# A change to a kernel

A Trainium2 kernel in raw Bass. Each change is traced through the code before it is run; then its result is given, and at the end why.

## The inputs

From the reference program:

~~~python
D_MODEL = 2048
BATCH = 1
SEQ = 256
DEPTH = 1
N_BRANCH = 4
MIX_W = D_MODEL // 4
POOL_GROUPS = 4
POOL_WINDOWS = (2, 4, 8, 16)
POOL_GC = MIX_W // POOL_GROUPS
POOL_OUT = D_MODEL // POOL_GROUPS
CONF_W = MIX_W
CONF_KERNEL = 31
SC_W = MIX_W
SC_KERNEL = 3
FN_GROUPS = 4
FN_GC = MIX_W // FN_GROUPS
OFF_A = 0
OFF_B = OFF_A + MIX_W
OFF_C = OFF_B + 2 * CONF_W
OFF_D = OFF_C + 3 * SC_W
OFF_G = OFF_D + MIX_W
N_IN = OFF_G + N_BRANCH * D_MODEL
N_GROUPS = 4
EXPERTS_PER_GROUP = 8
N_EXPERTS = N_GROUPS * EXPERTS_PER_GROUP
TOP_K = 2
D_EXPERT = D_MODEL // 4
EXPERT_BLOCK = 128
EPS = 1e-6
kernel_name = "hybrid_pool_conformer_shortconv_fnet_hmoe_adaln"
_drawn_inputs = setup_inputs
def setup_inputs(seed: int = 0) -> dict:
    key = jax.random.key(seed)
    ks = iter(jax.random.split(key, 32))
    L, D = DEPTH, D_MODEL
    def nrm(shape, scale):
        return jax.random.normal(next(ks), shape, jnp.float32) * scale
    return {
        "x": nrm((BATCH, SEQ, D), 1.0),
        "c": nrm((BATCH, D), 1.0),
        "ada_w": nrm((L, D, 6 * D), 0.5 * D ** -0.5),
        "ada_b": nrm((L, 6 * D), 0.01),
        "norm1_g": 1.0 + nrm((L, D), 0.02),
        "w_in": nrm((L, D, N_IN), D ** -0.5),
        "pool_w": nrm((L, POOL_GROUPS, POOL_GC, POOL_OUT), POOL_GC ** -0.5),
        "pool_scale": 1.0 + nrm((L, D), 0.02),
        "conf_dw_w": nrm((L, CONF_KERNEL, CONF_W), CONF_KERNEL ** -0.5),
        "conf_dw_b": nrm((L, CONF_W), 0.01),
        "conf_ln_g": 1.0 + nrm((L, CONF_W), 0.02),
        "conf_ln_b": nrm((L, CONF_W), 0.01),
        "conf_w_out": nrm((L, CONF_W, D), CONF_W ** -0.5),
        "sc_conv_w": nrm((L, SC_KERNEL, SC_W), SC_KERNEL ** -0.5),
        "sc_w_out": nrm((L, SC_W, D), SC_W ** -0.5),
        "fnet_w_out": nrm((L, MIX_W, D), MIX_W ** -0.5),
        "w_o": nrm((L, D, D), D ** -0.5),
        "norm2_g": 1.0 + nrm((L, D), 0.02),
        "rg_w": nrm((L, D, N_GROUPS), D ** -0.5),
        "rg_b": nrm((L, N_GROUPS), 0.01),
        "re_w": nrm((L, D, N_EXPERTS), D ** -0.5),
        "re_b": nrm((L, N_EXPERTS), 0.01),
        "exp_w1": nrm((L, N_EXPERTS, D, D_EXPERT), D ** -0.5),
        "exp_w3": nrm((L, N_EXPERTS, D, D_EXPERT), D ** -0.5),
        "exp_w2": nrm((L, N_EXPERTS, D_EXPERT, D), D_EXPERT ** -0.5),
        "final_g": 1.0 + nrm((D,), 0.02),
    }
def setup_inputs(seed=0):
    import zlib
    import numpy as np
    out = dict(_drawn_inputs(seed))
    spreads = {}
    factors = {'pool_scale': 16.62,
     'conf_dw_b': 8.0,
     'conf_ln_g': 21.099,
     'conf_ln_b': 34.809,
     'rg_b': 22.033,
     're_b': 30.777,
     'final_g': 7.459,
     'norm2_g': 4.314}
    for name, (base, spread) in spreads.items():
        noise = np.random.default_rng([zlib.crc32(name.encode()), seed]).standard_normal(out[name].shape)
        drawn = base * np.exp(spread * noise) if base else spread * noise
        out[name] = __import__('jax').numpy.asarray(drawn.astype(out[name].dtype))
    for name, factor in factors.items():
        out[name] = (out[name] * factor).astype(out[name].dtype)
    return out
~~~

## The kernel

This version passes the check below. Parts that the changes do not touch are left out, as marked.

~~~python
from contextlib import ExitStack
import concourse.bass as bass
from concourse import mybir
F32 = mybir.dt.float32
F32R = mybir.dt.float32r
BF16 = mybir.dt.bfloat16
I32 = mybir.dt.int32
ALU = mybir.AluOpType
ACT = mybir.ActivationFunctionType
AX_X = mybir.AxisListType.X
P = 128
D = 2048
S = 256
KT = D // P
TT = S // P
MIX = D // 4
MT = MIX // P
N_BRANCH = 4
# ... lines 19 to 21 left out
FT = F // P
# ... lines 23 to 26 left out
SLOT = 4096
N_SLOT = 7
W_SLOTS = 4
BW = 4
ADA = 5
H_HI = 6
AHEAD = 3
# ... lines 34 to 49 left out
SH1, SC1, GT1, SH2, SC2, GT2 = range(6)
# ... lines 51 to 54 left out
def build(nc, x, c, ada_w, ada_b, norm1_g, w_in, pool_w, pool_scale, conf_dw_w, conf_dw_b, conf_ln_g,
          conf_ln_b, branch_w, sc_conv_w, w_o, norm2_g, rg_w, rg_b, re_w, re_b, exp_w1, exp_w3,
          exp_w2, final_g, keep_consts, mix_consts, iota_const, out):
    with ExitStack() as ctx:
        def sb(name, shape, dt=F32):
            return ctx.enter_context(nc.sbuf_tensor(name, shape, dt))
        def sem(name):
            return ctx.enter_context(nc.semaphore(name))
        base = (nc.sbuf_base + 31) // 32 * 32
        ring = sb("ring", [P, N_SLOT, SLOT])
        r_h = sb("r_h", [P, KT * S])
        r_b = sb("r_b", [P, KT * S])
        r_m = sb("r_m", [P, 4096 + 2048 + 2176 + 2048])
# ... lines 68 to 72 left out
        scale2 = sb("scale2", [P, KT])
        ccol = sb("ccol", [P, KT])
        stat = sb("stat", [P, 32])
        def slot(s):
            return ring[:, s, :]
        hT = r_h[:, :].rearrange("p (c t) -> p c t", c=KT)
        x1 = r_h[:, :].rearrange("p (t d) -> p t d", t=TT)
        brT = r_b[:, :].rearrange("p (b c t) -> p b c t", b=N_BRANCH, c=MT)
        xn2 = r_b[:, :].rearrange("p (t d) -> p t d", t=TT)
        mergedT = r_m[:, 0:4096].rearrange("p (c t) -> p c t", c=KT)
# ... lines 83 to 94 stand in the diff
        YS = r_m[:, 0:KT * PADDED].rearrange("p (c j) -> p c j", c=KT)
# ... lines 96 to 101 stand in the diff
        def at(name, shape, dt, offset):
            return nc.alloc_sbuf_tensor_at(name, shape, dt, offset=base + offset)
        def chunk(s):
            return ring[:, s // 2, (s % 2) * 2048:(s % 2 + 1) * 2048]
        h_hi = at("h_hi", [P, KT, S], F32R, H_HI * SLOT * 4)
        h_lo = at("h_lo", [P, KT, S], F32R, N_SLOT * SLOT * 4)
# ... lines 108 to 113 stand in the diff
        w_hi = [hi_a[:, 0, :], hi_a[:, 1, :], hi_b[:, 0, :], hi_b[:, 1, :]]
        w_lo = [lo_a[:, 0, :], lo_a[:, 1, :], lo_b[:, 0, :], lo_b[:, 1, :]]
        xe = at("xe", [P, KT, 2 * NWIN], F32R, 81920)
        xparts = at("xparts", [P, 3, TT, D], BF16, 90112)
# ... lines 118 to 120 left out
        hid = r_c[:, 1664:2176].rearrange("p (f n) -> p f n", f=FT)
        xs = r_c[:, 2176:2688].rearrange("p (c n) -> p c n", c=HALF)
        h_sb = [r_m[:, e0:e0 + 512], r_c[:, 2688:3200]]
# ... lines 124 to 128 left out
        ident, ones, tri = keep[:, 0:128], keep[:, 128:256], keep[:, 256:384]
# ... lines 130 to 132 left out
        lg = sb("lg", [P, TT, 36])
        lrow = sb("lrow", [1, 36])
# ... lines 135 to 146 left out
        ps = ctx.enter_context(nc.psum_tensor("ps", [P, 8, 512], F32))
# ... lines 148 to 155 left out
        w_in_sem = [sem(f"w_in_sem{i}") for i in range(W_SLOTS)]
        w_used = sem("w_used")
        h_split = sem("h_split")
        h_parts = sem("h_parts")
# ... lines 160 to 165 stand in the diff
        xn_ready = sem("xn_ready")
        xT_done = sem("xT_done")
        xT_saved = sem("xT_saved")
        summed = sem("summed")
        mod_ready = sem("mod_ready")
        h_ready = sem("h_ready")
        unit_saved = sem("unit_saved")
        y_done = sem("y_done")
        y_saved = sem("y_saved")
# ... lines 175 to 187 left out
        diag_ready = sem("diag_ready")
        row_done = sem("row_done")
        row_saved = sem("row_saved")
        x_again = sem("x_again")
        iota_in = sem("iota_in")
        wo_done = sem("wo_done")
        x1_ready = sem("x1_ready")
# ... lines 195 to 200 stand in the diff
        mask_ready = sem("mask_ready")
        pos_done = sem("pos_done")
        cnt_ready = sem("cnt_ready")
        start_done = sem("start_done")
# ... lines 205 to 234 left out
        comb_done = sem("comb_done")
        x2_ready = sem("x2_ready")
        sq_done = sem("sq_done")
# ... lines 238 to 247 left out
        br_v = branch_w.rearrange("b (k p) n -> b p k n", p=P)
# ... lines 249 to 254 left out
        N_UNIT = len(UNIT_COLS)
        G0 = 2 * N_UNIT
        ADA0 = 16
        WO0 = G0 + N_BRANCH * 8
        UNITS = N_UNIT + 16
        def u_bank(n):
            return 4 * (n % 2)
        def y_bank(n):
            return 4 * (n % 2) + 2
        block = ctx.enter_context(nc.Block())
        @block.sync
        def _(sp):
            def load_ada(v, k, s, done):
                sp.dma_start(slot(s).rearrange("p (k n) -> p k n", k=2),
                             ada_v[:, 2 * k:2 * k + 2, bass.ds(v * D, D)]).then_inc(done, 16)
            def load_w(q, half, first):
                sp.dma_start(slot(q % W_SLOTS).rearrange("p (k n) -> p k n", k=8),
                             win_v[:, 8 * half:8 * half + 8, bass.ds(first, MIX)]
                             ).then_inc(w_in_sem[q % W_SLOTS], 16)
# ... lines 274 to 283 left out
            for q in range(G0):
                if q == 3:
                    sp.wait_ge(acc_step, 2 * (13))
                if q >= W_SLOTS:
                    sp.wait_ge(w_used, q - W_SLOTS + 1)
# ... lines 289 to 291 left out
            def gate_w(g, x):
                q = G0 + x
                if isinstance(g, int) and x < W_SLOTS and g == 0:
                    sp.wait_ge(w_used, q - W_SLOTS + 1)
                else:
                    sp.wait_ge(g_used, 4 * (x - W_SLOTS + 1) + 32 * g)
# ... lines 298 to 308 left out
            for j in range(4):
                gate_w(0, 2 * j + 2)
                ada_tiles(SC2, 4 * j, 2, 64)
                if j == 0:
                    sp.dma_start(slot(BW)[:, 0:2048].rearrange("p (q n) -> p q n", q=4),
                                 pool_w.rearrange("q c n -> c q n")).then_inc(bw_in, 16)
                gate_w(0, 2 * j + 3)
# ... lines 316 to 326 stand in the diff
                    if not last:
                        for i in range(2):
                            sp.wait_ge(acc_step, 80 + 2 * j + i - 1 + 8 * (g - 1))
# ... lines 330 to 335 stand in the diff
            for n in range(8):
                if n == 2:
# ... lines 338 to 351 stand in the diff
                for m, w in enumerate((e1_v, e3_v)):
                    sp.dma_start(chunk(c % 4)[:, m * 1024:(m + 1) * 1024].rearrange("p (k n) -> p k n", k=2),
                                 w[bass.ds(e, 1), :, 2 * c:2 * c + 2, :].rearrange("e p k n -> (e p) k n")
                                 ).then_inc(w13_in[c % 4], 16)
            def load_w2(e, q):
                sp.dma_start(chunk(4 + q).rearrange("p (f n) -> p f n", f=FT),
                             e2_v[bass.ds(e, 1), :, :, q * MIX:(q + 1) * MIX].rearrange("e p f n -> (e p) f n")
                             ).then_inc(w2_in[q], 16)
            for s in (2, 3, 0, 1):
# ... lines 361 to 367 stand in the diff
                    else:
                        load_w2(0, 2 * (s - 2) + h)
            sp.wait_ge(table_ready, 1)
            n_pass = sp.value_load(ntab[0:1, 0:1], min_val=NE, max_val=MAXPASS)
# ... lines 372 to 390 left out
            sp.dma_start(fgrow, final_g.rearrange("(o d) -> o d", o=1).broadcast_to([P, D])).then_inc(fg_in, 16)
            for t in range(TT):
                sp.wait_ge(fin_ready, t + 1)
                sp.dma_start(out_v[:, t, :], slot(2)[:, t * D:(t + 1) * D]).then_inc(out_done, 16)
            sp.wait_ge(out_done, 32)
        @block.gpsimd
        def _(pool):
            pool.dma_start(r_c[:, :], mix_consts).then_inc(mixc_in, 16)
            flat = "p t d -> p (t d)"
            for i in range(2):
# ... lines 401 to 404 left out
                nc.gpsimd.tensor_tensor(dst, r_b[:, :], xparts[:, i, :, :].rearrange(flat),
                                        ALU.subtract).then_inc(parts_sub, 1)
        @block.tensor
        def _(pe):
            mm = nc.tensor.matmul
# ... lines 410 to 414 left out
            nc.tensor.transpose(ps[:, 7, 320:336], crow, ident[0:KT, 0:KT]).then_inc(cols_t, 1)
# ... lines 416 to 431 left out
            pe.wait_ge(mod_ready, 1)
            sum_ada(SC1, 2)
            def unit_T(n, loaded):
                u = tiles(u_bank(n))
                for half in range(2):
                    q = (2 * n + half) % W_SLOTS
                    pe.wait_ge(w_in_sem[q], loaded)
# ... lines 439 to 446 left out
                    last.then_inc(w_used, 1)
            def unit_N(n, loaded):
                for half in range(2):
                    q = (2 * n + half) % W_SLOTS
                    pe.wait_ge(w_in_sem[q], loaded)
# ... lines 452 to 457 left out
                    last.then_inc(w_used, 1)
            pe.wait_ge(mod_ready, 2)
            for n in range(5):
                if n >= 2:
                    pe.wait_ge(unit_saved, n - 1)
# ... lines 463 to 475 left out
            for n in (5, 6):
                pe.wait_ge(unit_saved, n - 1)
                unit_N(n, 16 * (n // 2 + 1))
            pe.wait_ge(unit_saved, 6)
            pe.wait_ge(ln_step, 2)
            pe.wait_ge(mod_ready, 3)
# ... lines 482 to 488 left out
            pe.wait_ge(unit_saved, 7)
# ... lines 490 to 506 left out
            def gate_unit(g, j):
                u = tiles(u_bank(N_UNIT + j))
                for i in range(GATE_PIECES):
                    pe.wait_ge(g_lo_done, 8 * j + i + 1 + 32 * g)
                    hi = g_hi[i % 4]
                    lo = g_lo[:, (G0 + 2 * j + i // 4) % W_SLOTS, (i % 4) * 1024:(i % 4 + 1) * 1024]
# ... lines 513 to 524 left out
                    last.then_inc(g_used, 1)
            pw = slot(BW)[:, 0:2048].rearrange("p (q n) -> p q n", q=4)
            bw = slot(BW).rearrange("p (k n) -> p k n", k=4)
            for j in range(4):
# ... lines 529 to 531 left out
                elif j >= 2:
                    pe.wait_ge(unit_saved, n - 1)
                gate_unit(0, j)
                if j == 0:
                    pe.wait_ge(bw_in, 16)
                    pe.wait_ge(pool_ready, 1)
                    sum_ada(3, y_bank(n))
                    pe.wait_ge(mod_ready, 4)
                if j >= 2:
                    pe.wait_ge(y_saved, j - 1)
# ... lines 542 to 544 left out
                last.then_inc(y_done, 1)
            pe.wait_ge(y_saved, 3)
            pe.wait_ge(acc_step, 80)
            for k in range(KT):
                last = mm(ps[:, 6, k:k + 1], acc[:, k * P:(k + 1) * P], ones[:, 0:1], start=True, stop=True)
            last.then_inc(summed, 1)
            def branch_gate(g):
                for j in range(4):
# ... lines 553 to 558 stand in the diff
                    if j == 0:
                        pe.wait_ge(mod_ready, 5)
                    last = gate_y(n, MT, lambda k, f: bw[:, k, (j % 2) * MIX + f * P:(j % 2) * MIX + (f + 1) * P],
                                  lambda k: r_b[:, bass.ds(g * MT * S + k * S, S)])
                    last.then_inc(y_done, 1)
            with pe.Fori(1, N_BRANCH - 1) as g:
                branch_gate(g)
            pe.wait_ge(y_saved, 11)
            pe.wait_ge(acc_step, 96)
            for k in range(KT):
                last = mm(ps[:, 6, k:k + 1], acc[:, k * P:(k + 1) * P], ones[:, 0:1], start=True, stop=True)
# ... lines 570 to 599 stand in the diff
            for b in range(8):
                for k in (2 * b, 2 * b + 1):
                    for t in range(TT):
# ... lines 603 to 616 stand in the diff
            mm(ps[:, 1, 32:64], ones, mall[:, 0, :], start=True, stop=False)
            mm(ps[:, 1, 32:64], tri, mall[:, 1, :], start=False, stop=True)
            mm(ps[0:32, 2, 0:P], mall[:, 0, :], ones, start=True, stop=False)
            mm(ps[0:32, 2, 0:P], mall[:, 1, :], ones, start=False, stop=True).then_inc(pos_done, 1)
            pe.wait_ge(cnt_ready, 1)
            mm(ps[:, 3, 0:32], ct[:, 0, :], tri[0:32, 0:32], start=True, stop=True)
            mm(ps[0:32, 3, 32:33], tri[0:32, 0:32], ct[:, 0, 0:1], start=True, stop=True)
            mm(ps[0:32, 3, 33:34], tri[0:32, 0:32], ct[:, 1, 0:1], start=True, stop=True).then_inc(start_done, 1)
# ... lines 625 to 627 left out
            mm(ps[0:1, 2, 128:129], ones[0:32, 0:1], ct[:, 1, 0:1], start=True, stop=True).then_inc(pass_done, 1)
# ... lines 629 to 708 left out
            for t in range(TT):
# ... lines 710 to 714 left out
                for n in range(4):
# ... lines 716 to 718 left out
                    last.then_inc(comb_done, 1)
        @block.scalar
        def _(act):
            A = nc.scalar.activation
# ... lines 723 to 739 left out
            for t in range(TT):
                last = A(r_b[:, t * D:(t + 1) * D], x_in[:, t, :], ACT.Square, accum_out=stat[:, t:t + 1])
                last.then_inc(sq_done, 1)
            act.wait_ge(inv_ready, 1)
            A(stat[:, 2:4], stat[:, 2:4], ACT.Sqrt).then_inc(root_done, 1)
            act.wait_ge(root_done, 1)
            for t in range(TT):
                A(x_in[:, t, :], x_in[:, t, :], ACT.Copy, scale=stat[:, 2 + t:3 + t]).then_inc(xn_ready, 1)
            for b in range(8):
                act.wait_ge(xT_done, b + 1)
                A(r_h[:, b * 512:(b + 1) * 512], ps[:, b, :], ACT.Copy).then_inc(xT_saved, 1)
            act.wait_ge(mod_ready, 2)
# ... lines 752 to 756 left out
            act.wait_ge(w_used, 2 * (1))
            A(tmp[0], ps[:, 0:2, :], ACT.Sigmoid).then_inc(unit_saved, 1)
            act.wait_ge(w_used, 2 * (3))
            act.wait_ge(unit_saved, 2)
            A(tmp[0], ps[:, 0:2, :], ACT.Copy).then_inc(unit_saved, 1)
            act.wait_ge(conv_done, 2)
            act.wait_ge(sc_done, 1)
            A(pq[:, :, 0:S], brT[:, 1, :, :], ACT.Square).then_inc(ln_step, 1)
            act.wait_ge(inv_ready, 2)
            A(tmp[1][:, 0:S], tmp[1][:, 0:S], ACT.Sqrt).then_inc(root_done, 1)
# ... lines 767 to 770 left out
            act.wait_ge(w_used, 2 * (6))
            act.wait_ge(unit_saved, 5)
            A(tmp[0], ps[:, 4:6, :], ACT.Copy).then_inc(unit_saved, 1)
            act.wait_ge(w_used, 2 * (7))
            A(tmp[1], ps[:, 0:2, :], ACT.Copy).then_inc(unit_saved, 1)
            act.wait_ge(acc_step, 64)
            A(h_hi[:, :, :], hT, ACT.Copy).then_inc(h_split, 1)
            for q in range(4):
                act.wait_ge(dft_done, q + 1)
                act.wait_ge(ln_sum, 2)
                A(pq[:, q, :], ps[:, (2, 3, 6, 7)[q], :], ACT.Copy).then_inc(dft_saved, 1)
            act.wait_ge(pool_done, 1)
            A(r_b[:, 0:1024], ps[:, 0:2, :], ACT.Copy).then_inc(pool_ready, 1)
            act.wait_ge(dft_done, 5)
            A(r_b[:, 3072:4096], ps[:, 2:4, :], ACT.Copy).then_inc(dft_saved, 1)
            def gate(g, last):
                for j in range(4):
# ... lines 788 to 794 stand in the diff
                    A(tmp[n % 2], ps[:, u_bank(n):u_bank(n) + 2, :], ACT.Sigmoid).then_inc(unit_saved, 1)
            def gate_high(g, x):
                q = G0 + x // 4
                if x % 4 == 0:
                    act.wait_ge(w_in_sem[q % W_SLOTS], 16 * (q // W_SLOTS + 1) + 32 * g)
                if not (isinstance(g, int) and 32 * g + x < 4):
# ... lines 801 to 815 stand in the diff
                A(junk, x1[:, t, :], ACT.Square, accum_out=stat[:, 4 + t:5 + t]).then_inc(sq_done, 1)
            for t in range(TT):
                r = stat[:, 6 + t:7 + t]
                act.wait_ge(inv_ready, 3 + t)
                A(r, r, ACT.Sqrt).then_inc(root_done, 1)
                act.wait_ge(root_done, 3 + t)
                A(xn2[:, t, :], x1[:, t, :], ACT.Copy, scale=stat[:, 6 + t:7 + t]).then_inc(xn2_ready, 1)
            act.wait_ge(xn2_ready, 2)
            act.wait_ge(x1_ready, 8)
            A(xparts[:, 0, :, :], xn2, ACT.Copy).then_inc(parts_act, 1)
            for b in range(0, 8, 2):
                act.wait_ge(h2_t, b + 1)
                for k in (2 * b, 2 * b + 1):
                    A(h2T[:, k, :], tiles(b, 1)[:, k % 2, :], ACT.Identity, bias=mod[:, SH2, k:k + 1],
                      scale=scale2[:, k:k + 1]).then_inc(h2_ready, 1)
            act.wait_ge(r_ask, 1)
            A(r8[:, :, 1, 0:4], r8[:, :, 0, 0:4], ACT.Exp).then_inc(r_exp, 1)
            act.wait_ge(r_ask, 2)
            A(rs[:, 8, :], rs[:, 7, :], ACT.Exp).then_inc(r_exp, 1)
            act.wait_ge(parts_sub, 1)
            A(xparts[:, 1, :, :].rearrange("p t d -> p (t d)"), remain[:, :], ACT.Copy).then_inc(parts_act, 1)
            act.wait_ge(table_ready, 1)
            A(sel_e, sel[:, :, 0:NWIN], ACT.Copy).then_inc(sel_ready, 1)
            for half in range(2):
                act.wait_ge(xs_ready, half + 1)
                A(xe[:, half * HALF:(half + 1) * HALF, 0:NWIN], xs, ACT.Copy).then_inc(xhi_done, 1)
            act.wait_ge(selw_t, 1)
            A(wT[:, :, :], tiles(4), ACT.Copy).then_inc(wT_ready, 1)
            def xe_high(p, half):
                act.wait_ge(xs_ready, 2 * p + half + 1)
                A(xe[:, half * HALF:(half + 1) * HALF, 0:NWIN], xs, ACT.Copy).then_inc(xhi_done, 1)
            def select(p):
                off = act.value_load(otab[0:1, bass.ds(p + 2, 1)], min_val=0, max_val=PAIRS)
                act.wait_ge(gathered, 2 * p + 2)
                A(sel_e, sel[:, :, bass.ds(off, NWIN)], ACT.Copy).then_inc(sel_ready, 1)
            def silu(p):
                act.wait_ge(turned, p)
                A(silu_sb, ps[:, 1, 0:FT * NWIN], ACT.Silu).then_inc(silu_done, 1)
            def pieces(p, later):
# ... lines 855 to 869 left out
                A(h_sb[0], ps[:, 2, :], ACT.Copy).then_inc(h1_saved, 1)
# ... lines 871 to 878 left out
            for i in range(4):
                b = 4 * (i % 2)
                act.wait_ge(yT_done, i + 1)
                A(yn[:, i, 0:1024], ps[:, b:b + 2, :], ACT.Copy).then_inc(yT_savedA, 1)
            for t in range(TT):
                for n in range(4):
                    act.wait_ge(x2_ready, 4 * t + n + 1)
                    if t:
                        act.wait_ge(sq_done, 4 + n + 1)
                    A(squares[:, n * MIX:(n + 1) * MIX], x1[:, t, n * MIX:(n + 1) * MIX], ACT.Square,
                      accum_out=stat[:, 8 + 4 * t + n:9 + 4 * t + n]).then_inc(sq_done, 1)
                act.wait_ge(inv_ready, 5 + t)
                A(stat[:, 16 + t:17 + t], stat[:, 16 + t:17 + t], ACT.Sqrt).then_inc(root_done, 1)
        @block.vector
        def _(v):
            V = nc.vector
            steps = [0]
            def step(ins):
                steps[0] += 1
                ins.then_inc(chain_v, 1)
                v.wait_ge(chain_v, steps[0])
            v.wait_ge(cols_t, 1)
            V.tensor_copy(col[:, :], ps[:, 7, 0:N_COL]).then_inc(cols_ready, 1)
            V.tensor_copy(ccol[:, :], ps[:, 7, 320:336]).then_inc(cols_ready, 1)
            v.wait_ge(cols_ready, 2)
            v.wait_ge(sq_done, 2)
            step(V.tensor_scalar(stat[:, 2:4], stat[:, 0:2], 1.0 / D, EPS, ALU.mult, ALU.add))
            V.reciprocal(stat[:, 2:4], stat[:, 2:4]).then_inc(inv_ready, 1)
            def ada_chunk(s, k, first):
                w = slot(s).rearrange("p (k n) -> p k n", k=2)
                for i in range(2):
                    kk = 2 * k + i
# ... lines 911 to 916 left out
            for n in range(ADA0):
# ... lines 918 to 923 left out
                if n % 8 == 7:
                    m = n // 8
                    v.wait_ge(summed, m + 1)
                    V.tensor_tensor(mod[:, m, :], ps[:, 2, 0:KT], col[:, C_ADA + m * KT:C_ADA + (m + 1) * KT],
                                    ALU.add).then_inc(mod_ready, 1)
            v.wait_ge(mod_ready, 2)
            V.scalar_tensor_tensor(out=scale1[:, :], in0=mod[:, SC1, :], scalar=1.0, in1=col[:, C_N1:C_N1 + KT],
                                   op0=ALU.add, op1=ALU.mult).then_inc(cols_ready, 1)
            V.memset(r_m[:, 6144:6144 + MT * (S + CONF_K - 1) + MT * (S + SC_K - 1)], 0.0).then_inc(cols_ready, 1)
# ... lines 933 to 940 left out
            def save_mod(m, bank):
                v.wait_ge(summed, m + 1)
                V.tensor_tensor(mod[:, m, :], ps[:, bank, 0:KT], col[:, C_ADA + m * KT:C_ADA + (m + 1) * KT],
                                ALU.add).then_inc(mod_ready, 1)
            for n in range(6):
                ada_more_chunk(n)
            v.wait_ge(w_used, 2 * (2))
            v.wait_ge(unit_saved, 1)
            step(V.tensor_tensor(vpad[:, :, 15:15 + S], tiles(4), tmp[0].rearrange("p (c t) -> p c t", c=MT), ALU.mult))
            v.sem_inc(unit_saved, 1)
# ... lines 951 to 967 left out
            v.wait_ge(w_used, 2 * (4))
            v.wait_ge(unit_saved, 3)
            step(V.tensor_tensor(cxpad[:, :, 1:1 + S], tiles(4), tmp[0].rearrange("p (c t) -> p c t", c=MT), ALU.mult))
            v.sem_inc(unit_saved, 1)
# ... lines 972 to 990 left out
            V.tensor_tensor(brT[:, 1, :, :], brT[:, 1, :, :], mrow.unsqueeze(1).broadcast_to([P, MT, S]),
                            ALU.subtract).then_inc(conv_done, 1)
            v.wait_ge(w_used, 2 * (5))
            V.tensor_tensor(brT[:, 2, :, :], tiles(0), z, ALU.mult).then_inc(unit_saved, 1)
# ... lines 995 to 999 left out
            V.tensor_tensor(brT[:, 1, :, :], brT[:, 1, :, :], mrow.unsqueeze(1).broadcast_to([P, MT, S]),
                            ALU.mult).then_inc(conv_done, 1)
# ... lines 1002 to 1004 left out
            def ada_one(k, loaded, before, kcol):
                v.wait_ge(ada_tile[k % 2], loaded)
                w = slot(ADA)[:, k % 2 * D:(k % 2 + 1) * D]
                if k == 0:
                    ins = V.tensor_scalar(acc, w, kcol, None, ALU.mult)
                else:
                    ins = V.scalar_tensor_tensor(out=acc, in0=w, scalar=kcol, in1=acc, op0=ALU.mult, op1=ALU.add)
                ins.then_inc(acc_step, 1)
                v.wait_ge(acc_step, before + 1)
            def gate_low(g, x):
                q = (G0 + x // 4) % W_SLOTS
                v.wait_ge(g_hi_done, x + 1 + 32 * g)
                V.tensor_tensor(g_lo[:, q, (x % 4) * 1024:(x % 4 + 1) * 1024],
                                slot(q)[:, (x % 4) * 1024:(x % 4 + 1) * 1024], g_hi[x % 4].bitcast(F32),
                                ALU.subtract).then_inc(g_lo_done, 1)
            v.wait_ge(h_split, 1)
            v.wait_ge(w_used, G0)
            for i in range(4):
                V.tensor_tensor(h_lo[:, 4 * i:4 * i + 4, :], hT[:, 4 * i:4 * i + 4, :],
# ... lines 1024 to 1040 stand in the diff
                    ins = V.scalar_tensor_tensor(out=mergedT[:, 4 * j + f, :], in0=tiles(y_bank(n))[:, f, :],
                                                 scalar=col[:, C_PS + 4 * j + f:C_PS + 4 * j + f + 1],
                                                 in1=tmp[n % 2][:, f * S:(f + 1) * S], op0=ALU.mult, op1=ALU.mult)
                ins.then_inc(y_saved, 1)
            save_mod(SC2, 6)
            V.memset(acc, 0.0).then_inc(acc_zero, 1)
            v.wait_ge(acc_zero, 1)
            def branch_gate(g, last):
                for j in range(4):
                    n = N_UNIT + j
                    for i in range(8):
# ... lines 1052 to 1057 stand in the diff
                                    ccol[:, bass.ds(8 * (g - 1) + k, 1)])
                    v.wait_ge(y_done, 4 * g + j + 1)
                    v.wait_ge(unit_saved, n + 1 + 4 * g)
                    gy = tmp[n % 2]
                    V.tensor_tensor(gy, ps[:, y_bank(n):y_bank(n) + 2, :].rearrange("p b n -> p (b n)"), gy,
                                    ALU.mult).then_inc(merge_step, 1)
                    v.wait_ge(merge_step, 4 * g + j - 3)
# ... lines 1065 to 1079 stand in the diff
            v.wait_ge(row_saved, 1)
# ... lines 1081 to 1087 stand in the diff
            for t in range(TT):
                v.wait_ge(sq_done, 3 + t)
                step(V.tensor_scalar(stat[:, 6 + t:7 + t], stat[:, 4 + t:5 + t], 1.0 / D, EPS, ALU.mult, ALU.add))
                V.reciprocal(stat[:, 6 + t:7 + t], stat[:, 6 + t:7 + t]).then_inc(inv_ready, 1)
            for b in range(1, 8, 2):
# ... lines 1093 to 1099 stand in the diff
                step(V.scalar_tensor_tensor(out=key, in0=key, scalar=-float(PER_GROUP), in1=io8[:, :, 0:n],
# ... lines 1101 to 1108 stand in the diff
            step(V.tensor_tensor(ghot, lg[:, :, 0:4], b8(rs[:, 0, :], 4), ALU.is_equal))
            first_of(ghot, ghot, rs[:, 1, :], 4)
            v.wait_ge(r_exp, 1)
            step(V.tensor_reduce(rs[:, 2, :], r8[:, :, 1, 0:4], AX_X, ALU.add))
            step(V.reciprocal(rs[:, 3, :], rs[:, 2, :]))
            for t in range(TT):
                step(V.tensor_tensor(ra[:, t, :, :], lg[:, t, 4:36].rearrange("p (g e) -> p g e", g=4),
                                     r8[:, t, 2, 0:4].unsqueeze(2).broadcast_to([P, 4, PER_GROUP]), ALU.mult))
# ... lines 1117 to 1135 left out
            V.tensor_tensor(ra[:, :, :, :].rearrange(flat), m1[:, :, :, :].rearrange(flat),
                            m2[:, :, :, :].rearrange(flat), ALU.add).then_inc(mask_ready, 1)
# ... lines 1138 to 1202 left out
            def xs_made(p, half):
# ... lines 1204 to 1207 left out
                V.tensor_tensor(xs, gat, wide(scale2[:, ks], HALF), ALU.mult).then_inc(xe_step, 1)
                v.wait_ge(xe_step, 2 * p + half + 1)
                V.tensor_tensor(xs, xs, wide(mod[:, SH2, ks], HALF), ALU.add).then_inc(xs_ready, 1)
# ... lines 1211 to 1215 left out
            def save_output(p, off, q):
                v.wait_ge(w2_used, 4 * p + q + 5)
                V.tensor_tensor(YS[:, 4 * q:4 * q + 4, bass.ds(off, NWIN)], ye[:, 4 * q:4 * q + 4, :],
                                wide(mod[:, GT2, 4 * q:4 * q + 4], 4), ALU.mult).then_inc(ye_saved, 1)
# ... lines 1220 to 1224 left out
            def pieces(p, off):
# ... lines 1226 to 1244 left out
                        xe_low(p + 1, 0)
                if off is not None:
                    save_output(p, off, 2)
                v.wait_ge(piece_used, 16 * p + 16 + 4)
# ... lines 1249 to 1256 stand in the diff
                xe_low(0, half)
            n_pass = v.value_load(ntab[0:1, 0:1], min_val=NE, max_val=MAXPASS)
            pieces(0, None)
            with v.Fori(1, MAXPASS) as p:
                with v.If(p < n_pass):
                    pieces(p, v.value_load(otab[0:1, bass.ds(p, 1)], min_val=0, max_val=PAIRS))
            hidden(n_pass)
            last_off = v.value_load(otab[0:1, bass.ds(n_pass, 1)], min_val=0, max_val=PAIRS)
            for q in range(4):
                save_output(n_pass, last_off, q)
            v.wait_ge(ye_saved, 4 * n_pass)
            v.sem_inc(yT_savedV, 1)
            yn = ring[:, 0:2, :].rearrange("p s (i d) -> p (s i) d", d=D)
            for i in range(4):
# ... lines 1271 to 1283 stand in the diff
                step(V.tensor_scalar(r, r, 1.0 / D, EPS, ALU.mult, ALU.add))
                V.reciprocal(r, r).then_inc(inv_ready, 1)
# ... lines 1286 to 1291 stand in the diff
    keep = np.zeros((P, N_KEEP), np.float32)
    keep[:, 0:128] = np.eye(P)
    keep[:, 128:256] = 1.0
    keep[:, 256:384] = i[:, None] < i[None, :]
# ... lines 1296 to 1301 left out
    for q, w in enumerate(POOL_WINDOWS):
        left = w // 2
        lo, hi = np.clip(t - left, 0, S), np.clip(t + w - left, 0, S)
# ... lines 1305 to 1341 left out
~~~

## The check

Each version is built for the chip and then run in the instruction-level simulator with its race detector on. The run must end, and the outputs must be finite and agree with the reference within bounds. A version can fail by a data race, a semaphore race, a deadlock, NaN or inf, wrong values, a read of memory that it has not written, or a refusal by the build. The simulator fills memory that was never written with NaN and refuses most reads of bytes that still belong to an earlier tile.

## Change 1, to the kernel above

~~~diff
--- before.py
+++ after.py
@@ -83,12 +83,12 @@
         x_in = r_m[:, 0:4096].rearrange("p (t d) -> p t d", t=TT)
         h2T = mergedT
         tmp = [r_m[:, 4096:5120], r_m[:, 5120:6144]]
-        gt1row = r_m[:, 4096:6144]
+        gt1row = ring[:, 5, 2048:4096]
         vpad = r_m[:, 6144:6144 + MT * (S + CONF_K - 1)].rearrange("p (c t) -> p c t", c=MT)
         o = 6144 + MT * (S + CONF_K - 1)
         cxpad = r_m[:, o:o + MT * (S + SC_K - 1)].rearrange("p (c t) -> p c t", c=MT)
         pq = r_m[:, 6144:6144 + 2048].rearrange("p (q n) -> p q n", q=4)
-        diag = r_m[:, 6144:6144 + 2048].rearrange("p (c k) -> p c k", c=KT)
+        diag = r_m[:, 8320:8320 + 2048].rearrange("p (c k) -> p c k", c=KT)
         junk = r_m[:, 6144:6144 + 2048]
         acc = r_m[:, 8320:8320 + 2048]
         iota = r_m[:, 8320:8320 + 512]
@@ -96,6 +96,7 @@
         e0 = KT * PADDED
         rw = r_m[:, e0:e0 + KT * 36].rearrange("p (c n) -> p c n", c=KT)
         silu_sb = r_m[:, e0 + 576:e0 + 832]
+        logitT = r_m[0:36, e0 + 576:e0 + 832]
         pool_c = r_c[:, 0:2048].rearrange("p (s q t) -> p s q t", s=TT, q=4)
         dftp = r_c[:, 2048:3072].rearrange("p (s n) -> p s n", s=TT)
         dftc = r_c[:, 3072:3328]
@@ -108,6 +109,8 @@
         g_lo = at("g_lo", [P, W_SLOTS, SLOT], F32R, 0)
         mix_hi = at("mix_hi", [P, 3, 1024], F32R, 188928)
         pad_hi = at("pad_hi", [P, 1024], F32R, 172032)
+        m_hi_a, m_hi_b = (at(f"m_hi_{i}", [P, KT // 2, S], F32R, i * SLOT * 4) for i in (5, 6))
+        m_lo = at("m_lo", [P, KT, S], F32R, 147456)
         g_hi = [mix_hi[:, 0, :], mix_hi[:, 1, :], mix_hi[:, 2, :], pad_hi[:, :]]
         hi_a, lo_a = at("hi_a", [P, 2, 1024], F32R, 65536), at("lo_a", [P, 2, 1024], F32R, 73728)
         hi_b, lo_b = at("hi_b", [P, 2, 1024], F32R, 131072), at("lo_b", [P, 2, 1024], F32R, 139264)
@@ -160,6 +163,8 @@
         g_hi_done = sem("g_hi_done")
         g_lo_done = sem("g_lo_done")
         g_used = sem("g_used")
+        m_hi_done = sem("m_hi_done")
+        m_parts = sem("m_parts")
         bw_in = sem("bw_in")
         cols_t = sem("cols_t")
         cols_ready = sem("cols_ready")
@@ -195,6 +200,9 @@
         xn2_ready = sem("xn2_ready")
         h2_t = sem("h2_t")
         h2_ready = sem("h2_ready")
+        h2_readyV = sem("h2_readyV")
+        logit_saved = sem("logit_saved")
+        logit_t = sem("logit_t")
         logit_done = sem("logit_done")
         r_exp = sem("r_exp")
         r_ask = sem("r_ask")
@@ -316,11 +324,6 @@
                 ada_tiles(SC2, 4 * j + 2, 2, 64)
             def branch_loads(g, last):
                 for j in range(4):
-                    if j % 2 == 0:
-                        sp.wait_ge(y_done, 4 * g + j)
-                        sp.dma_start(slot(BW).rearrange("p (k n) -> p k n", k=4),
-                                     br_v[bass.ds(g - 1, 1), :, :, j * MIX:(j + 2) * MIX]
-                                     .rearrange("b p k n -> (b p) k n")).then_inc(bw_in, 16)
                     for x in (2 * j + 2, 2 * j + 3):
                         if x < 8 or not last:
                             gate_w(g, x)
@@ -330,6 +333,11 @@
                             sp.dma_start(slot(ADA)[:, i * D:(i + 1) * D],
                                          ada_kp[bass.ds((g - 1) * 8 + 2 * j + i, 1), :, GT2 * D:(GT2 + 1) * D]
                                          .rearrange("k p n -> (k p) n")).then_inc(ada_tile[i], 16)
+                    if j % 2 == 0:
+                        sp.wait_ge(y_done, 4 * g + j)
+                        sp.dma_start(slot(BW).rearrange("p (k n) -> p k n", k=4),
+                                     br_v[bass.ds(g - 1, 1), :, :, j * MIX:(j + 2) * MIX]
+                                     .rearrange("b p k n -> (b p) k n")).then_inc(bw_in, 16)
             with sp.Fori(1, N_BRANCH - 1) as g:
                 branch_loads(g, False)
             branch_loads(N_BRANCH - 1, True)
@@ -338,14 +346,14 @@
                     sp.wait_ge(g_used, 8 * 16)
                     sp.dma_start(x1, x_v).then_inc(x_again, 16)
                 if n == 3:
-                    sp.wait_ge(mod_ready, 6)
+                    sp.wait_ge(row_done, 1)
                     sp.dma_start(iota, iota_const).then_inc(iota_in, 16)
                     sp.dma_start(rw[:, :, 0:4], rg_w.rearrange("(k p) n -> p k n", p=P)).then_inc(iota_in, 16)
                     sp.dma_start(rw[:, :, 4:36], re_w.rearrange("(k p) n -> p k n", p=P)).then_inc(iota_in, 16)
                 if n < W_SLOTS:
                     sp.wait_ge(g_used, 4 * (32 + n - W_SLOTS + 1))
                 else:
-                    sp.wait_ge(w_used, G0 + n - W_SLOTS + 1)
+                    sp.wait_ge(g_used, 128 + 4 * (n - W_SLOTS + 1))
                 sp.dma_start(slot((WO0 + n) % W_SLOTS).rearrange("p (k n) -> p k n", k=2),
                              wo_v[:, 2 * n:2 * n + 2, :]).then_inc(w_in_sem[(WO0 + n) % W_SLOTS], 16)
             def load_w13(e, c):
@@ -361,7 +369,7 @@
                 if s == 1:
                     sp.wait_ge(wo_done, 8)
                 else:
-                    sp.wait_ge(w_used, G0 + 5 + (s - 2) % 4)
+                    sp.wait_ge(g_used, 128 + 4 * (5 + (s - 2) % 4))
                 for h in range(2):
                     if s < 2:
                         load_w13(0, 2 * s + h)
@@ -553,6 +561,13 @@
                     n = N_UNIT + j
                     pe.wait_ge(unit_saved, N_UNIT - 1 + j + 4 * g)
                     gate_unit(g, j)
+                    if j == 3 and isinstance(g, int):
+                        pe.wait_ge(diag_ready, 1)
+                        pe.wait_ge(y_saved, 15)
+                        pe.wait_ge(unit_saved, UNITS - 1)
+                        for m in range(4):
+                            last = mm(ps[:, 4 + m, :], ones, diag[:, 4 * m:4 * m + 4, :], start=True, stop=True)
+                        last.then_inc(row_done, 1)
                     if j % 2 == 0:
                         pe.wait_ge(bw_in, 16 * (2 * (g - 1) + j // 2 + 2))
                     pe.wait_ge(y_saved, 4 * g + j - 1)
@@ -570,30 +585,33 @@
             last.then_inc(summed, 1)
             pe.wait_ge(mod_ready, 6)
             branch_gate(N_BRANCH - 1)
-            pe.wait_ge(diag_ready, 1)
-            pe.wait_ge(y_saved, 15)
-            pe.wait_ge(unit_saved, UNITS - 1)
-            for n in range(4):
-                last = mm(ps[:, 4 + n, :], ones, diag[:, 4 * n:4 * n + 4, :], start=True, stop=True)
-            last.then_inc(row_done, 1)
-            pe.wait_ge(y_saved, 16)
-            pe.wait_ge(mod_ready, 6)
-            pe.wait_ge(unit_saved, UNITS)
             pe.wait_ge(row_saved, 1)
-            for i in range(8):
-                s = (WO0 + i) % W_SLOTS
-                pe.wait_ge(w_in_sem[s], 16 * ((WO0 + i) // W_SLOTS + 1))
-                w = slot(s).rearrange("p (k n) -> p k n", k=2)
-                for t in range(TT):
-                    for n in range(4):
-                        for kk in range(2):
-                            k = 2 * i + kk
-                            last = mm(ps[:, 4 * t + n, :], mergedT[:, k, t * P:(t + 1) * P],
-                                      w[:, kk, n * MIX:(n + 1) * MIX], start=(k == 0), stop=(k == KT - 1))
-                        if i == 7:
-                            last.then_inc(wo_done, 1)
-                if i < 7:
-                    last.then_inc(w_used, 1)
+            def wo_products(k, t, n):
+                y = 2 * k + n // 2
+                hi = g_hi[y % 4][:, (n % 2) * MIX:(n % 2 + 1) * MIX]
+                o = (y % 4) * 1024 + (n % 2) * MIX
+                lo = g_lo[:, (WO0 + y // 4) % W_SLOTS, o:o + MIX]
+                m_hi = (m_hi_a, m_hi_b)[k // 8][:, k % 8, t * P:(t + 1) * P]
+                mm(ps[:, 4 * t + n, :], m_hi, hi, start=(k == 0), stop=False)
+                mm(ps[:, 4 * t + n, :], m_hi, lo, start=False, stop=False)
+                return mm(ps[:, 4 * t + n, :], m_lo[:, k, t * P:(t + 1) * P], hi, start=False, stop=(k == KT - 1))
+            for y in range(28):
+                pe.wait_ge(g_lo_done, 128 + y + 1)
+                if y % 8 == 0:
+                    pe.wait_ge(m_parts, y // 8 + 1)
+                for t in (1, 0):
+                    if y == 0 and t == 0:
+                        pe.wait_ge(y_saved, 16)
+                        pe.wait_ge(unit_saved, UNITS)
+                    for n in (2 * (y % 2), 2 * (y % 2) + 1):
+                        last = wo_products(y // 2, t, n)
+                last.then_inc(g_used, 1)
+            pe.wait_ge(g_lo_done, 128 + 32)
+            for t in range(TT):
+                for n in range(4):
+                    for k in (14, 15):
+                        last = wo_products(k, t, n)
+                    last.then_inc(wo_done, 1)
             pe.wait_ge(x1_ready, 8)
             for t in range(TT):
                 pe.wait_ge(xn2_ready, t + 1)
@@ -603,14 +621,19 @@
                         last = nc.tensor.transpose(tiles(b, 1)[:, k % 2, t * P:(t + 1) * P],
                                                    xn2[:, t, k * P:(k + 1) * P], ident)
                 last.then_inc(h2_t, 1)
-            pe.wait_ge(h2_ready, 16)
             pe.wait_ge(iota_in, 48)
-            for t in range(TT):
-                for k in range(KT):
-                    mm(ps[:, 0, t * 36:(t + 1) * 36], h2T[:, k, t * P:(t + 1) * P], rw[:, k, :],
-                       start=(k == 0), stop=False)
-                last = mm(ps[:, 0, t * 36:(t + 1) * 36], ones[0:1, :], lrow[0:1, :], start=False, stop=True)
+            for k in range(KT):
+                if k % 2 == 0:
+                    pe.wait_ge((h2_ready, h2_readyV)[k // 2 % 2], 2 * (k // 4) + 2)
+                mm(ps[0:36, 0, 0:S], rw[:, k, :], h2T[:, k, :], start=(k == 0), stop=False)
+            for t in range(TT):
+                last = mm(ps[0:36, 0, t * P:(t + 1) * P], lrow[0:1, :], ones[0:1, :], start=False, stop=True)
             last.then_inc(logit_done, 1)
+            pe.wait_ge(logit_saved, 1)
+            for t in range(TT):
+                last = nc.tensor.transpose(ps[:, 1, t * 36:(t + 1) * 36], logitT[:, t * P:(t + 1) * P],
+                                           ident[0:36, 0:36])
+            last.then_inc(logit_t, 1)
             pe.wait_ge(mask_ready, 1)
             mall = ra[:, :, :, :].rearrange("p t g e -> p t (g e)")
             mm(ps[:, 1, 0:32], tri, mall[:, 0, :], start=True, stop=True)
@@ -788,7 +811,11 @@
                     for x in range(8 * j + AHEAD, 8 * j + 8 + AHEAD):
                         if x < 32 or not last:
                             gate_high(g, x)
+                        else:
+                            wo_high(x - 32)
                     n = N_UNIT + j
+                    if last and j >= 2:
+                        merged_high(j - 2)
                     act.wait_ge(g_used, 8 * (j + 1) + 32 * g)
                     if not (isinstance(g, int) and 4 * g + j < 2):
                         act.wait_ge(y_saved, 4 * g + j - 1)
@@ -801,15 +828,30 @@
                     act.wait_ge(g_used, x - 3 + 32 * g)
                 A(g_hi[x % 4], slot(q % W_SLOTS)[:, (x % 4) * 1024:(x % 4 + 1) * 1024], ACT.Copy
                   ).then_inc(g_hi_done, 1)
+            def wo_high(y):
+                q = WO0 + y // 4
+                if y % 4 == 0:
+                    act.wait_ge(w_in_sem[q % W_SLOTS], 16 * (q // W_SLOTS + 1))
+                act.wait_ge(g_used, 128 + y - 3)
+                A(g_hi[y % 4], slot(q % W_SLOTS)[:, (y % 4) * 1024:(y % 4 + 1) * 1024], ACT.Copy
+                  ).then_inc(g_hi_done, 1)
+            def merged_high(j):
+                act.wait_ge(y_saved, 13 + j)
+                A((m_hi_a, m_hi_b)[j // 2][:, j % 2 * 4:j % 2 * 4 + 4, :], mergedT[:, 4 * j:4 * j + 4, :], ACT.Copy
+                  ).then_inc(m_hi_done, 1)
             for x in range(AHEAD):
                 gate_high(0, x)
             gate(0, False)
             with act.Fori(1, N_BRANCH - 1) as g:
                 gate(g, False)
             gate(N_BRANCH - 1, True)
+            merged_high(2)
             act.wait_ge(row_done, 1)
-            act.wait_ge(y_saved, 16)
             A(gt1row, ps[:, 4:8, :], ACT.Copy).then_inc(row_saved, 1)
+            wo_high(AHEAD)
+            merged_high(3)
+            for y in range(AHEAD + 1, 32):
+                wo_high(y)
             for t in range(TT):
                 act.wait_ge(x1_ready, 4 * t + 4)
                 act.wait_ge(sq_done, 2 + t)
@@ -1024,17 +1066,15 @@
                                 h_hi[:, 4 * i:4 * i + 4, :].bitcast(F32), ALU.subtract).then_inc(h_parts, 1)
             for x in range(AHEAD):
                 gate_low(0, x)
+            ADA_AT = {8 + 3 * k // 2: (k,) for k in range(16)}
             for j in range(4):
                 n = N_UNIT + j
                 for i in range(8):
                     gate_low(0, 8 * j + AHEAD + i)
-                    if j == 0 and i == 4:
-                        save_mod(SH2, y_bank(n))
-                        for k in range(4):
-                            ada_one(k, 16 * (k // 2 + 1), 64 + k, ccol[:, k:k + 1])
-                    elif j and i % 2:
-                        k = 4 * j + i // 2
+                    for k in ADA_AT.get(8 * j + i, ()):
                         ada_one(k, 16 * (k // 2 + 1), 64 + k, ccol[:, k:k + 1])
+                if j == 0:
+                    save_mod(SH2, y_bank(n))
                 v.wait_ge(y_done, j + 1)
                 v.wait_ge(unit_saved, n + 1)
                 for f in range(4):
@@ -1052,6 +1092,8 @@
                         x = 8 * j + AHEAD + i
                         if x < 32 or not last:
                             gate_low(g, x)
+                        else:
+                            wo_low(x - 32)
                         if not last and i in (2, 5):
                             k = 2 * j + i // 4
                             ada_one(k + 16, 128 + 16 * (k // 2 + 1) + 64 * (g - 1), 80 + k + 8 * (g - 1),
@@ -1065,15 +1107,34 @@
                     v.wait_ge(y_saved, 4 * g + j - 3)
                     m = r_m[:, j * 1024:(j + 1) * 1024]
                     V.tensor_tensor(m, m, gy, ALU.add).then_inc(y_saved, 1)
+                    if last and j == 2:
+                        merged_low(0)
+            def wo_low(y):
+                q = (WO0 + y // 4) % W_SLOTS
+                v.wait_ge(g_hi_done, 128 + y + 1)
+                V.tensor_tensor(g_lo[:, q, (y % 4) * 1024:(y % 4 + 1) * 1024],
+                                slot(q)[:, (y % 4) * 1024:(y % 4 + 1) * 1024], g_hi[y % 4].bitcast(F32),
+                                ALU.subtract).then_inc(g_lo_done, 1)
+            def merged_low(j):
+                v.wait_ge(y_saved, 13 + j)
+                v.wait_ge(m_hi_done, j + 1)
+                V.tensor_tensor(m_lo[:, 4 * j:4 * j + 4, :], mergedT[:, 4 * j:4 * j + 4, :],
+                                (m_hi_a, m_hi_b)[j // 2][:, j % 2 * 4:j % 2 * 4 + 4, :].bitcast(F32), ALU.subtract
+                                ).then_inc(m_parts, 1)
             with v.Fori(1, N_BRANCH - 1) as g:
                 branch_gate(g, False)
             save_mod(GT2, 6)
-            branch_gate(N_BRANCH - 1, True)
-            v.wait_ge(mod_ready, 5)
-            v.wait_ge(g_used, 8 * 16)
+            v.wait_ge(mod_ready, 6)
             V.tensor_tensor(diag, ident.unsqueeze(1).broadcast_to([P, KT, P]),
                             mod[:, GT1, :].unsqueeze(2).broadcast_to([P, KT, P]), ALU.mult).then_inc(diag_ready, 1)
-            v.wait_ge(mod_ready, 6)
+            branch_gate(N_BRANCH - 1, True)
+            wo_low(AHEAD)
+            merged_low(1)
+            merged_low(2)
+            wo_low(AHEAD + 1)
+            merged_low(3)
+            for y in range(AHEAD + 2, 32):
+                wo_low(y)
             step(V.scalar_tensor_tensor(out=scale2[:, :], in0=mod[:, SC2, :], scalar=1.0, in1=col[:, C_N2:C_N2 + KT],
                                         op0=ALU.add, op1=ALU.mult))
             v.wait_ge(x_again, 16)
@@ -1081,7 +1142,7 @@
             for t in range(TT):
                 for n in range(4):
                     v.wait_ge(wo_done, 4 * t + n + 1)
-                    prod = slot(6)[:, (n % 2) * MIX:(n % 2 + 1) * MIX]
+                    prod = slot(5)[:, (n % 2) * MIX:(n % 2 + 1) * MIX]
                     step(V.tensor_tensor(prod, ps[:, 4 * t + n, :], gt1row[:, n * MIX:(n + 1) * MIX], ALU.mult))
                     x1n = x1[:, t, n * MIX:(n + 1) * MIX]
                     V.tensor_tensor(x1n, x1n, prod, ALU.add).then_inc(x1_ready, 1)
@@ -1093,7 +1154,7 @@
                 v.wait_ge(h2_t, b + 1)
                 for k in (2 * b, 2 * b + 1):
                     V.tensor_scalar(h2T[:, k, :], tiles(b, 1)[:, k % 2, :], scale2[:, k:k + 1], mod[:, SH2, k:k + 1],
-                                    ALU.mult, ALU.add).then_inc(h2_ready, 1)
+                                    ALU.mult, ALU.add).then_inc(h2_readyV, 1)
             def b8(ap, n):
                 return ap.unsqueeze(2).broadcast_to([P, TT, n])
             def first_of(out_hot, key, least, n):
@@ -1101,8 +1162,11 @@
                                             op0=ALU.mult, op1=ALU.add))
                 step(V.tensor_reduce(least, key, AX_X, ALU.min))
                 step(V.tensor_tensor(out_hot, key, b8(least, n), ALU.is_equal))
+            step(V.memset(hid, 0.0))
             v.wait_ge(logit_done, 1)
-            step(V.tensor_copy(lg[:, :, :], ps[:, 0, 0:72].rearrange("p (t n) -> p t n", t=TT)))
+            V.tensor_copy(logitT, ps[0:36, 0, 0:S]).then_inc(logit_saved, 1)
+            v.wait_ge(logit_t, 1)
+            step(V.tensor_copy(lg[:, :, :], ps[:, 1, 0:72].rearrange("p (t n) -> p t n", t=TT)))
             step(V.tensor_reduce(rs[:, 0, :], lg[:, :, 0:4], AX_X, ALU.max))
             V.tensor_tensor(r8[:, :, 0, 0:4], lg[:, :, 0:4], b8(rs[:, 0, :], 4), ALU.subtract).then_inc(r_ask, 1)
             ghot = r8[:, :, 2, 0:4]
@@ -1249,8 +1313,6 @@
                 V.tensor_copy(h_sb[1], ps[:, 3, :]).then_inc(h3_saved, 1)
                 if off is not None:
                     save_output(p, off, 3)
-            v.wait_ge(h2_ready, 16)
-            step(V.memset(hid, 0.0))
             v.sem_inc(lo_done, 8)
             for half in range(2):
                 xs_made(0, half)
@@ -1271,13 +1333,12 @@
                 b = 4 * (i % 2) + 2
                 v.wait_ge(yT_done, i + 1)
                 V.tensor_copy(yn[:, i, 1024:2048], ps[:, b:b + 2, :].rearrange("p b n -> p (b n)")).then_inc(yT_savedV, 1)
-            for t in range(TT):
-                for n in range(4):
-                    v.wait_ge(comb_done, 4 * t + n + 1)
-                    x1n = x1[:, t, n * MIX:(n + 1) * MIX]
-                    V.tensor_tensor(x1n, x1n, ps[:, 4 * t + n, :], ALU.add).then_inc(x2_ready, 1)
             v.wait_ge(fg_in, 16)
-            for t in range(TT):
+            def add_moe(t, n):
+                v.wait_ge(comb_done, 4 * t + n + 1)
+                x1n = x1[:, t, n * MIX:(n + 1) * MIX]
+                V.tensor_tensor(x1n, x1n, ps[:, 4 * t + n, :], ALU.add).then_inc(x2_ready, 1)
+            def last_norm(t):
                 v.wait_ge(sq_done, 4 + 4 * (t + 1))
                 r = stat[:, 16 + t:17 + t]
                 step(V.tensor_reduce(r, stat[:, 8 + 4 * t:12 + 4 * t], AX_X, ALU.add))
@@ -1286,6 +1347,13 @@
                 v.wait_ge(root_done, 5 + t)
                 V.scalar_tensor_tensor(out=slot(2)[:, t * D:(t + 1) * D], in0=x1[:, t, :], scalar=r,
                                        in1=fgrow, op0=ALU.mult, op1=ALU.mult).then_inc(fin_ready, 1)
+            for n in range(4):
+                add_moe(0, n)
+            add_moe(1, 0)
+            last_norm(0)
+            for n in range(1, 4):
+                add_moe(1, n)
+            last_norm(1)
 def constants():
     import numpy as np
     i = np.arange(P)
~~~

### Trace

1. The diff, in order.
- Views: `gt1row` becomes ring slot 5 [2048:4096], `diag` becomes r_m[8320:10368], `logitT` is r_m[0:36, e0+576:e0+832]. New `m_hi_a`, `m_hi_b`, `m_lo`. New semaphores.
- SP: the BW load follows the weight and ADA loads. The iota/rw load waits `row_done`. `w_o` and expert loads wait `g_used`.
- PE: row products move inside the last j=3. `w_o` becomes three fp32r products per tile. Router logits are built transposed in bank 0 and turned into bank 1.
- ACT: `wo_high`, `merged_high`, `gt1row` copy.
- DVE: `ADA_AT`, later `save_mod(SH2)`, `wo_low`, `merged_low`, earlier `diag`, `prod` in slot 5, `h2_readyV`, logit copies, early `hid` memset, reordered final norm.

2. Byte map. ring is 7×16384 = 114688. r_h is 114688..131072, r_b ..147456, and r_m 147456..188928.
- `m_lo` at 147456 holds 16384 bytes, exactly `mergedT` (in place).
- `m_hi_a` is 8192 bytes, slot 5 [0:2048]; `m_hi_b` is slot 6 [0:2048]. `gt1row` takes the other half of slot 5, so they are disjoint.
- `pad_hi` at 172032 is (172032−147456)/4 = 6144, so `g_hi[3]` is r_m[6144:7168]. `junk` is still r_m[6144:8192]. This pair is carried to step 8.

3. `diag` over `acc`: is the GT2 sum still being read? DVE waits `mod_ready` 6, which `save_mod(GT2, 6)` raises after `summed`; PE's reads of `acc` are done. The iota and rw DMAs then wait `row_done`, so PE has finished reading `diag`. Closed.

4. Row products at g=3, j=3 write banks 4..7. N_UNIT is 7 (G0 = 14, UNITS = 23), so unit 9 used banks 4,5 and y banks 6,7. `y_saved` 15 and `unit_saved` 22 release both. Unit 10 uses banks 0..3. `row_done` comes before the last `y_done`, and its waits need only j=2 work, so there is no cycle.

5. SP order: can BW after ADA block? For g, j=2, loads x=6,7 need `g_used` 12 and 16 past 32g, given by units 0 and 1. The ADA waits are 83 and 84 at g=1, given by DVE in j=0,1, whose BW half is already loaded. The BW load then waits `y_done` 4g+2. At j=3, x=8,9 need 20 and 24, given by unit 2; ADA needs 85 and 86, given in DVE's j=2 before its `y_done` wait. Closed.
`ADA_AT` places k at 8,9,11,...,30. Whether every SC2 tile arrives depends on `ada_tiles`, whose body is left out. With a two-tile ring, k=9 at position 21 needs piece 24, weight load x=6, issued before it. `save_mod(SH2)` at the end of j=0 precedes position 8, so `acc` is not overwritten before the sum.

6. `w_o` pipeline. `wo_high(0..2)` run in j=3 with `g_used` ≥ 125,126,127. WO0 = 46, slot 2, needs w_in_sem 192; load n=0 waits `g_used` 116, so it can arrive.
ACT then does `merged_high(2)` (y_saved 15), row copy, `wo_high(3)` (128), and `merged_high(3)` (y_saved 16). DVE does wo_low 0..2, the last save, wo_low 3, then merged_low 1,2, wo_low 4, and merged_low 3. `wo_low(4)` needs `wo_high(4)` at `g_used` 129, from PE y=0, which needs only m_parts 1 and piece 0. No cycle appears.
Is `h_hi` still read when `m_hi_b` is written? ACT has passed `g_used` 128, which closes it. `m_hi_a` over ADA follows y_saved 13, after all GT2 steps.
PE y=0 writes banks 4 and 5 after `row_saved`, and banks 0 and 1 after y_saved 16 and unit_saved 23.
Middle trip y=16: m_parts 3 and lo piece 145. Last pipelined trip y=27 raises `g_used` to 156; `wo_high(31)` waits 156.
Slot loads: n=4 waits 132. Expert loads for slots 2,3,0 wait 148,152,156, matching n=4,5,6; slot 1 waits `wo_done` 8.

7. `prod` in slot 5 [0:1024] is written after `wo_done` 1, while PE still runs k=14,15. Those read `(m_hi_a, m_hi_b)[k // 8]` = `m_hi_b` in slot 6. The products with k<8 preceded `wo_done` 1, since matmuls complete in program order. This is disjoint and ordered.

8. Now `junk`. PE ends with `for t in range(TT): for n in range(4): for k in (14, 15): last = wo_products(k, t, n)`, then `last.then_inc(wo_done, 1)`.
With y = 2k + n//2, k=15 and n=2,3 give y=31 and `g_hi[31 % 4]` = `g_hi[3]` = r_m[6144:7168]. It is read at t=0 and again at t=1, n=2 and n=3.
ACT, after `wo_high(31)`, runs at t=0: `act.wait_ge(x1_ready, 4 * t + 4)` = 4, `act.wait_ge(sq_done, 2 + t)` = 2 (already met), then `A(junk, x1[:, t, :], ACT.Square, ...)`, writing r_m[6144:8192].
Does x1_ready 4 cover the t=1 reads? DVE raises the fourth x1_ready after `v.wait_ge(wo_done, 4 * t + n + 1)` = 4. `wo_done` 4 is t=0, n=3. The t=1 groups raise 5..8, and nothing ACT waited for depends on 7 or 8. PE waits for nothing between t=0 and t=1.
Before the change, PE took the weights from their slots and only `diag`, whose reads `row_done` closed, lay at 6144; that is why `junk` was safe.

9. Is the overlap real in time? After `wo_done` 4, PE has four groups of six 512-column products: about 24×216 ns ≈ 5.2 µs warm. DVE needs two 512-wide operations for n=3, under 2 µs if it keeps pace. ACT may then write while PE is reading `g_hi[3]` for n=2,3. Even with different timing, no semaphore orders the pair. The values, if hit, would spoil banks 6 and 7.

10. Remaining places. PE's k=0 logit product waits h2_ready 2, so bank 0's tiles are read; bank 1's tiles are freed by h2_readyV 2. Pairs alternate ACT/DVE with thresholds 2,2,4,4,...,8,8. `logitT` is written on 36 partitions before the turn reads them; it lies past rw. `hid` (r_c 1664..) is over `mix_hi`, whose reads ended with `wo_done` 8. Final norm t=0 needs sq_done 8, raised from x2_ready 1..4, all before `last_norm(0)`. These orders close.

11. Forecast: the build and run should proceed, with one fault met: the ScalarE write of `junk` over `pad_hi` is unordered with TensorE's t=1 reads of `g_hi[3]`. That ordering gap exists on every schedule, so the race detector should report it ahead of any wrong value.

Verdict before the run: it fails with a data race (chance of passing: 6 in 100).

### Result

The version failed with a data race.

~~~text
RaceCondition: Single-core race (core 0)
WRITE(r_m) without proper synchronization with prior op READ(pad_hi_53) which is PE instruction #4210, but this WRITE is only synchronized with PE instructions through #4192.
Prior Instruction I-4439 :  PE Matmult out=[dt.float32@ps_set+3072:[[4096, 128], [1, 512]]] in=[dt.float32r@pad_hi_53_set:[[1024, 128], [1, 512]], dt.float32r@m_lo_56_set+3968:[[4096, 128], [1, 128]]] start_tensor_calc=False stop_tensor_calc=True tile_size=(128, 128) tile_position=(0, 0)  update:S[wo_done]++1
Current Instruction I-5789 : ACT Activation wait:S[sq_done]>=2 out=[dt.float32@r_m_set+6144:[[10368, 128], [1, 2048]], dt.float32@stat_set+4:[[32, 128], [1, 1]]] in=[dt.float32@r_h_set:[[4096, 128], [1, 2048]], 0, 1, 0] func=ActivationFunctionType.Square  update:S[sq_done]++1
~~~

## Why change 1 failed

Another version passed the same check. Against the failing version:

~~~diff
--- before.py
+++ after.py
@@ -89,7 +89,6 @@
         cxpad = r_m[:, o:o + MT * (S + SC_K - 1)].rearrange("p (c t) -> p c t", c=MT)
         pq = r_m[:, 6144:6144 + 2048].rearrange("p (q n) -> p q n", q=4)
         diag = r_m[:, 8320:8320 + 2048].rearrange("p (c k) -> p c k", c=KT)
-        junk = r_m[:, 6144:6144 + 2048]
         acc = r_m[:, 8320:8320 + 2048]
         iota = r_m[:, 8320:8320 + 512]
         YS = r_m[:, 0:KT * PADDED].rearrange("p (c j) -> p c j", c=KT)
@@ -626,9 +625,8 @@
                 if k % 2 == 0:
                     pe.wait_ge((h2_ready, h2_readyV)[k // 2 % 2], 2 * (k // 4) + 2)
                 mm(ps[0:36, 0, 0:S], rw[:, k, :], h2T[:, k, :], start=(k == 0), stop=False)
-            for t in range(TT):
-                last = mm(ps[0:36, 0, t * P:(t + 1) * P], lrow[0:1, :], ones[0:1, :], start=False, stop=True)
-            last.then_inc(logit_done, 1)
+            mm(ps[0:36, 0, 0:S], lrow[0:1, :], ones[0:1, :].unsqueeze(1).broadcast_to([1, TT, P]), start=False,
+               stop=True).then_inc(logit_done, 1)
             pe.wait_ge(logit_saved, 1)
             for t in range(TT):
                 last = nc.tensor.transpose(ps[:, 1, t * 36:(t + 1) * 36], logitT[:, t * P:(t + 1) * P],
@@ -854,8 +852,7 @@
                 wo_high(y)
             for t in range(TT):
                 act.wait_ge(x1_ready, 4 * t + 4)
-                act.wait_ge(sq_done, 2 + t)
-                A(junk, x1[:, t, :], ACT.Square, accum_out=stat[:, 4 + t:5 + t]).then_inc(sq_done, 1)
+                A(xn2[:, t, :], x1[:, t, :], ACT.Square, accum_out=stat[:, 4 + t:5 + t]).then_inc(sq_done, 1)
             for t in range(TT):
                 r = stat[:, 6 + t:7 + t]
                 act.wait_ge(inv_ready, 3 + t)
~~~

ScalarE squares row block 0 with `A(junk, x1[:, t, :], ACT.Square, ...)`, writing r_m[6144:8192]. `pad_hi` at byte 172032 is r_m[6144:7168], since (172032−147456)/4 = 6144, and it is `g_hi[3]`.

The new `w_o` products read it for k=15, n=2,3 at both t. ScalarE waits `x1_ready` 4, which rests on `wo_done` 4, the end of t=0, n=3. The t=1 products come later and nothing holds ScalarE for them.

The message names one: output ps+3072 is bank 6 (t=1, n=2), and m_lo+3968 = 15·256+128 is k=15, t=1. PE #4192 to #4210 is 18 matmuls, the three groups n=0,1,2 of six each.

The deciding rule is the message's: a write must be synchronized with the earlier read. In the starting kernel `w_o` came from its slots, and ScalarE had passed `row_done` before `junk`.

The repair deletes `junk` and sends the squares to `xn2[:, t, :]`, in r_b, which no `w_o` product reads. That cures the race. The passing version also merges the two logit bias products into one; that hunk does not touch `junk` or `pad_hi`. The removed `sq_done` wait had ordered successive writes of one `junk`; the two xn2 halves are disjoint.

A chip could be harmed too: engines synchronize only through semaphores, so squares can replace weights before t=1 reads them. Wrong values are likely, not run.

The trace in hindsight. The forecast was right. Step 8 decided it: the message names exactly `pad_hi` read at t=1, n=2, and a ScalarE write at r_m+6144. The message says nothing on step 9's timing, which the finding does not need.

One side remark in step 8 is false: "only `diag`, whose reads `row_done` closed, lay at 6144". The gate pieces in `g_hi[3]` lay there too; DVE's `v.wait_ge(g_used, 8 * 16)` before `diag` covered those reads. The conclusion that `junk` had been safe stands.

Step 6 says that PE's y=0 "needs only m_parts 1 and piece 0". It also waits for `row_saved` 1, `y_saved` 16 and `unit_saved` 23, as the same step says further on. Those come from work that precedes `wo_low(4)` on DVE and `wo_high(4)` on ScalarE, so the conclusion that there is no cycle stands.

Step 5 left SC2 tile arrival to the unprinted body of `ada_tiles`; the passing version, with those lines unchanged, settles that doubt for the simulator. The orders claimed in steps 4, 6, 7 and 10 also stand in that passing version.

To carry over. When a change makes an engine read a staging buffer in a later phase, list every name that overlaps its bytes and check that each later writer waits for the last read, here the t=1 products, and not only for the t=0 results.
